# A change to a kernel

A Trainium2 kernel in Tile. Each change is traced through the code before it is run; then its result is given, and at the end why.

## The inputs

From the reference program:

~~~python
D_MODEL = 1024
BATCH = 1
SEQ = 1024
DEPTH = 1
N_HEADS_A = 4
HEAD_DIM_A = 64
W_A = N_HEADS_A * 2 * HEAD_DIM_A
N_HEADS_B = 4
HEAD_DIM_B = D_MODEL // 8
W_B = N_HEADS_B * HEAD_DIM_B
CONV_W = 4
Q_BLOCK = 128
MLSTM_CHUNK = 64
EPS = 1e-6
N_IN = 4 * W_A + 5 * W_B + 2 * N_HEADS_B + 2 * D_MODEL
kernel_name = "hybrid_diffattn_mlstm_gated_merge"
_drawn_inputs = setup_inputs
def setup_inputs(seed: int = 0) -> dict:
    key = jax.random.key(seed)
    ks = jax.random.split(key, 14)
    nrm = jax.random.normal
    x = nrm(ks[0], (BATCH, SEQ, D_MODEL), jnp.float32)
    norm_pre = 1.0 + 0.05 * nrm(ks[1], (DEPTH, D_MODEL), jnp.float32)
    norm_post = 1.0 + 0.05 * nrm(ks[2], (DEPTH, D_MODEL), jnp.float32)
    w_in = nrm(ks[3], (DEPTH, D_MODEL, N_IN), jnp.float32) * D_MODEL ** -0.5
    b_i = 0.1 * nrm(ks[4], (DEPTH, N_HEADS_B), jnp.float32)
    b_f = jnp.linspace(3.0, 6.0, N_HEADS_B, dtype=jnp.float32)[None, :] + 0.01 * nrm(ks[5], (DEPTH, N_HEADS_B), jnp.float32)
    b_if = jnp.concatenate([b_i, b_f], axis=-1)
    conv_qk = nrm(ks[6], (DEPTH, CONV_W, 2 * W_B), jnp.float32) * CONV_W ** -0.5
    lambda_qk = 0.1 * nrm(ks[7], (DEPTH, 4, HEAD_DIM_A), jnp.float32)
    norm_a = 1.0 + 0.05 * nrm(ks[8], (DEPTH, W_A), jnp.float32)
    norm_b = 1.0 + 0.05 * nrm(ks[9], (DEPTH, W_B), jnp.float32)
    w_a = nrm(ks[10], (DEPTH, W_A, D_MODEL), jnp.float32) * W_A ** -0.5
    w_b = nrm(ks[11], (DEPTH, W_B, D_MODEL), jnp.float32) * W_B ** -0.5
    w_out = nrm(ks[12], (DEPTH, D_MODEL, D_MODEL), jnp.float32) * D_MODEL ** -0.5
    return {"x": x, "norm_pre": norm_pre, "norm_post": norm_post, "w_in": w_in,
            "b_if": b_if, "conv_qk": conv_qk, "lambda_qk": lambda_qk,
            "norm_a": norm_a, "norm_b": norm_b, "w_a": w_a, "w_b": w_b, "w_out": w_out}
def setup_inputs(seed=0):
    import zlib
    import numpy as np
    out = dict(_drawn_inputs(seed))
    spreads = {}
    factors = {}
    for name, (base, spread) in spreads.items():
        noise = np.random.default_rng([zlib.crc32(name.encode()), seed]).standard_normal(out[name].shape)
        drawn = base * np.exp(spread * noise) if base else spread * noise
        out[name] = __import__('jax').numpy.asarray(drawn.astype(out[name].dtype))
    for name, factor in factors.items():
        out[name] = (out[name] * factor).astype(out[name].dtype)
    return out
~~~

## The kernel

This version passes the check below.

~~~python
import math
from contextlib import ExitStack
import concourse.bass as bass
import concourse.tile as tile
from concourse import mybir
from concourse._compat import with_exitstack
from concourse.masks import make_identity
F32 = mybir.dt.float32
F32R = mybir.dt.float32r
AF = mybir.ActivationFunctionType
ALU = mybir.AluOpType
PSUM = bass.MemoryType.PSUM
DRAM = bass.MemoryType.DRAM
P = 128
S = 1024
D = 1024
KT = D // P
NT = S // P
EPS = 1e-6
LAM_INIT = 0.8 - 0.6 * math.exp(-0.3 * 0)
NEG = -1.0e30
QA, KA, VA, ZA = 0, 512, 1024, 1536
QB, KB, VB, OB, ZB = 2048, 2560, 3072, 3584, 4096
GATES, GA, GB = 4608, 4616, 5640
NG = 8
CW = 264
WARM = 15
FB = 3
FW = (1.0, 0.6, 1.3, 1.0)
GB_AT = ((), (0, 1), (2, 3), (4, 5, 6, 7))
SUPPLY = (41.0, 51.0, 51.0, 51.0)
@with_exitstack
def kernel_body(
    ctx: ExitStack,
    tc: tile.TileContext,
    x: bass.AP,
    norm_pre: bass.AP,
    norm_post: bass.AP,
    w_in: bass.AP,
    b_if: bass.AP,
    conv_qk: bass.AP,
    lambda_qk: bass.AP,
    norm_a: bass.AP,
    norm_b: bass.AP,
    w_a: bass.AP,
    w_b: bass.AP,
    w_out: bass.AP,
    out: bass.AP,
):
    nc = tc.nc
    cp = ctx.enter_context(tc.tile_pool(name="cp", bufs=1))
    hp = ctx.enter_context(tc.tile_pool(name="hp", bufs=1))
    wp = ctx.enter_context(tc.tile_pool(name="wp", bufs=3))
    pp = ctx.enter_context(tc.tile_pool(name="pp", bufs=4))
    tp = ctx.enter_context(tc.tile_pool(name="tp", bufs=1))
    sp = ctx.enter_context(tc.tile_pool(name="sp", bufs=2))
    dp = ctx.enter_context(tc.tile_pool(name="dp", bufs=1, space=DRAM))
    ps_acc = ctx.enter_context(tc.tile_pool(name="ps_acc", bufs=3, space=PSUM))
    ps_s = ctx.enter_context(tc.tile_pool(name="ps_s", bufs=1, space=PSUM))
    ps_m = ctx.enter_context(tc.tile_pool(name="ps_m", bufs=3, space=PSUM))
    w_in_v = w_in[0].rearrange("(k p) n -> p k n", p=P)
    w_a_v = w_a[0].rearrange("(k p) n -> p k n", p=P)
    w_b_v = w_b[0].rearrange("(k p) n -> p k n", p=P)
    w_out_v = w_out[0].rearrange("(k p) n -> p k n", p=P)
    ordered = [False]
    def pin(ins):
        if ordered[0]:
            tc.keep_in_program_order(ins)
    def mm(*args, **kw):
        pin(nc.tensor.matmul(*args, **kw))
    def tr(**kw):
        pin(nc.tensor.transpose(**kw))
    def acc(name):
        return ps_acc.tile([P, 512], F32, tag="acc", name=name)
    def misc(name):
        return ps_m.tile([P, 512], F32, tag="m", name=name)
    def drain(gen):
        for _ in gen:
            pass
    def load_raw(name, shape, parts):
        raw = wp.tile(shape, F32, tag="raw", name=f"raw_{name}", bufs=2)
        for dst, src in parts:
            nc.sync.dma_start(dst(raw), src)
        return raw
    def split_raw(name, shape, raw, pool=None, tags=("wh", "wl"), bufs=3):
        pool = wp if pool is None else pool
        hi = pool.tile(shape, F32R, tag=tags[0], name=f"wh_{name}", bufs=bufs)
        lo = pool.tile(shape, F32R, tag=tags[1], name=f"wl_{name}", bufs=bufs)
        nc.scalar.copy(hi, raw)
        nc.vector.tensor_sub(lo, raw, hi.bitcast(F32))
        return hi, lo
    def load_split(name, shape, parts, **kw):
        return split_raw(name, shape, load_raw(name, shape, parts), **kw)
    def load_cols(name, view, c0, nk=KT):
        return load_split(
            name, [P, nk, P], [(lambda r: r, view[:, :, c0 : c0 + P])]
        )
    ident = cp.tile([P, P], F32, name="ident")
    make_identity(nc, ident)
    hh = hp.tile([P, KT, S], F32R, tag="hh", name="hh")
    hl = hp.tile([P, KT, S], F32R, tag="hl", name="hl")
    x_tags = ("I", "I", "J", "H")
    x_tiles = []
    def load_x(tt):
        xt = tp.tile([P, D], F32, tag=x_tags[tt % 4], name=f"x_{tt}",
                     bufs=2 if x_tags[tt % 4] == "I" else 1)
        for n0 in range(0, D, 512 if tt == 0 else D):
            n1 = n0 + (512 if tt == 0 else D)
            nc.sync.dma_start(xt[:, n0:n1], x[0, tt * P : (tt + 1) * P, n0:n1])
        x_tiles.append(xt)
    def half_parts(chunk, half):
        ks = slice(half * 4, half * 4 + 4)
        if chunk == 0:
            return CW, [
                (lambda r: r[:, :, 0:NG], w_in_v[:, ks, GATES : GATES + NG]),
                (lambda r: r[:, :, NG:CW], w_in_v[:, ks, VB : VB + 256]),
            ]
        c0 = {1: VB + 256, 2: OB, 3: OB + 256, 4: VA, 5: VA + 256}[chunk]
        return 256, [(lambda r: r, w_in_v[:, ks, c0 : c0 + 256])]
    def load_chunk(chunk, **kw):
        raws = []
        for half in range(2):
            n, parts = half_parts(chunk, half)
            raws.append(load_raw(f"c{chunk}_{half}", [P, 4, n], parts))
        def split():
            return n, [
                split_raw(f"c{chunk}_{half}", [P, 4, n], raws[half], **kw) for half in range(2)
            ]
        return split
    ones = cp.tile([P, P], F32, name="ones")
    nc.vector.memset(ones, 1.0)
    load_x(0)
    wst = cp.tile([P, 1], F32, name="wst")
    nc.scalar.activation(wst, ones[:, 0:1], AF.Square)
    pw = ps_s.tile([P, S], F32, tag="S", name="warm")
    for _ in range(WARM):
        nc.tensor.matmul(pw[:, 0:P], ones, ones, start=True, stop=True)
    npre = tp.tile([P, D], F32, tag="N", name="npre")
    nc.sync.dma_start(npre, norm_pre[0].partition_broadcast(P))
    chunk0 = load_chunk(0)
    load_x(1)
    chunk1 = load_chunk(1, pool=tp, tags=("A", "B"), bufs=2)
    scr = tp.tile([P, S], F32, tag="L", name="scr")
    lqk, lj, rows = scr[:, 0:256], scr[:, 256:320], scr[0:40, 320:448]
    uT, muT, gwT = scr[0:32, 448:576], scr[0:32, 576:832], scr[0:64, 832:960]
    nc.sync.dma_start(rows[0:32, :], conv_qk[0].rearrange("t (b p) -> (t b) p", p=P))
    nc.sync.dma_start(rows[32:36, :], norm_a[0].rearrange("(b p) -> b p", p=P))
    nc.sync.dma_start(rows[36:40, :], norm_b[0].rearrange("(b p) -> b p", p=P))
    bif = cp.tile([P, NG], F32, name="bif")
    nc.sync.dma_start(bif, b_if[0].partition_broadcast(P))
    nc.sync.dma_start(
        lqk, lambda_qk[0].rearrange("a b -> (a b)").partition_broadcast(P)
    )
    mhalf = cp.tile([P, 8], F32, name="mhalf")
    nc.gpsimd.memset(mhalf, -0.5)
    tri = cp.tile([P, P], F32, name="tri")
    nc.gpsimd.affine_select(
        out=tri, in_=ones, pattern=[[1, P]], compare_op=ALU.is_ge, fill=0.0,
        base=0, channel_multiplier=-1,
    )
    mask = cp.tile([P, P], F32, name="mask")
    nc.gpsimd.memset(mask, 0.0)
    nc.gpsimd.affine_select(
        out=mask, in_=mask, pattern=[[1, P]], compare_op=ALU.is_ge, fill=NEG,
        base=0, channel_multiplier=-1,
    )
    def norm_tile(tt):
        xt = x_tiles[tt]
        junk = tp.tile([P, D], F32, tag="K", name=f"xj_{tt}")
        st = sp.tile([P, 3], F32, tag="xst", name=f"xst_{tt}")
        parts = ((0, 512), (512, D)) if tt == 0 else ((0, D),)
        nc.scalar.activation(
            junk[:, : parts[0][1]], xt[:, : parts[0][1]], AF.Square, accum_out=st[:, 0:1]
        )
        if tt == 0:
            nc.vector.tensor_tensor_reduce(
                out=junk[:, 512:], in0=xt[:, 512:], in1=xt[:, 512:], scale=1.0, scalar=0.0,
                op0=ALU.mult, op1=ALU.add, accum_out=st[:, 1:2],
            )
            nc.vector.tensor_add(st[:, 0:1], st[:, 0:1], st[:, 1:2])
        nc.vector.tensor_scalar(st[:, 1:2], st[:, 0:1], 1.0 / D, EPS, ALU.mult, ALU.add)
        nc.gpsimd.tensor_tensor(st[:, 2:3], st[:, 1:2], mhalf[:, 0:1], ALU.pow)
        for n0, n1 in parts:
            nc.vector.scalar_tensor_tensor(
                out=xt[:, n0:n1], in0=xt[:, n0:n1], scalar=st[:, 2:3], in1=npre[:, n0:n1],
                op0=ALU.mult, op1=ALU.mult,
            )
        for half in range(2):
            pt = misc(f"xT_{tt}_{half}")
            for j in range(4):
                tr(
                    out=pt[:, j * P : (j + 1) * P],
                    in_=xt[:, (half * 4 + j) * P : (half * 4 + j + 1) * P],
                    identity=ident,
                )
            dst = (slice(None), slice(half * 4, half * 4 + 4), slice(tt * P, (tt + 1) * P))
            src = pt.rearrange("p (k t) -> p k t", k=4)
            nc.scalar.copy(hh[dst], src)
            nc.vector.tensor_sub(hl[dst], src, hh[dst].bitcast(F32))
    def tok_mm(chunk, tt):
        n, halves = chunk
        ps = acc("tok")
        ts_ = slice(tt * P, (tt + 1) * P)
        seq = [(half, k, i) for half in range(2) for k in range(4) for i in range(3)]
        if tt == 0:
            seq.sort(key=lambda e: (e[0], e[2], e[1]))
        for n_, (half, k, i) in enumerate(seq):
            a, b = ((hh, 0), (hl, 0), (hh, 1))[i]
            mm(
                ps[:, :n], a[:, half * 4 + k, ts_], halves[half][b][:, k, :],
                start=(n_ == 0), stop=(n_ == len(seq) - 1),
            )
            if n_ % 8 == 7:
                yield 0.85
        return ps
    gt = cp.tile([P, NG, NT], F32, name="gt")
    def big(name, shape, dtype=F32):
        return pp.tile(shape, dtype, tag="p", name=name)
    vb = [big(f"vb_{i}", [P, NT, 2, P + 1]) for i in range(2)]
    so = [big(f"so_{i}", [P, NT, 2, P + 1]) for i in range(2)]
    for i in range(2):
        nc.gpsimd.memset(vb[i][:, :, :, P : P + 1], 1.0)
        nc.gpsimd.memset(so[i][:, :, :, P : P + 1], 0.0)
    def tok_pass(ch, chunk, tt):
        ps = yield from tok_mm(chunk, tt)
        src = ps[:, 0:256].rearrange("p (h e) -> p h e", h=2)
        if ch == 0:
            nc.vector.tensor_add(gt[:, :, tt], ps[:, 0:NG], bif)
            nc.vector.tensor_copy(
                vb[0][:, tt, :, 0:P], ps[:, NG:CW].rearrange("p (h e) -> p h e", h=2)
            )
        elif ch == 1:
            nc.scalar.copy(vb[1][:, tt, :, 0:P], src)
        elif ch < 4:
            nc.scalar.activation(so[ch - 2][:, tt, :, 0:P], src, AF.Tanh, scale=0.5)
        else:
            nc.scalar.copy(va[ch - 4][:, tt], src)
    norm_tile(0)
    chunk0 = chunk0()
    for tt in range(NT):
        if tt + 2 < NT:
            load_x(tt + 2)
        if tt + 1 < NT:
            norm_tile(tt + 1)
        if tt == 0:
            chunk1 = chunk1()
        drain(tok_pass(0, chunk0, tt))
        drain(tok_pass(1, chunk1, tt))
    cols = cp.tile([P, 40], F32, name="cols")
    pc = misc("rowsT")
    tr(out=pc[:, 0:40], in_=rows, identity=ident[0:40, 0:40])
    nc.vector.tensor_scalar(cols[:, 0:32], pc[:, 0:32], 0.5, None, ALU.mult)
    nc.vector.tensor_scalar(cols[:, 32:36], pc[:, 32:36], 0.5 * (1.0 - LAM_INIT), None, ALU.mult)
    nc.vector.tensor_scalar(cols[:, 36:40], pc[:, 36:40], 0.5, None, ALU.mult)
    lam_s = cp.tile([P, 4], F32, name="lam_s")
    neglam = cp.tile([P, 1], F32, name="neglam")
    for i in range(2):
        nc.vector.tensor_tensor_reduce(
            out=lj, in0=lqk[:, i * 128 : i * 128 + 64], in1=lqk[:, i * 128 + 64 : i * 128 + 128],
            scale=1.0, scalar=0.0, op0=ALU.mult, op1=ALU.add, accum_out=lam_s[:, i : i + 1],
        )
    nc.scalar.activation(lam_s[:, 2:4], lam_s[:, 0:2], AF.Exp)
    nc.vector.tensor_sub(neglam, lam_s[:, 3:4], lam_s[:, 2:3])
    nc.vector.tensor_scalar(neglam, neglam, -LAM_INIT, None, ALU.add)
    ig = gt[:, 0:4, :].rearrange("p h c -> p (h c)")
    fg = gt[:, 4:8, :].rearrange("p h c -> p (h c)")
    def g32(name, n=32):
        return cp.tile([P, n], F32, name=name)
    ga_abs, ga_y, ga_w, ga_c, lf = (g32(f"gs{i}") for i in range(5))
    nc.vector.scalar_tensor_tensor(out=ga_abs, in0=fg, scalar=-1.0, in1=fg, op0=ALU.mult, op1=ALU.max)
    nc.scalar.activation(ga_y, ga_abs, AF.Exp, scale=-1.0)
    nc.vector.tensor_scalar(ga_w, ga_y, 1.0, None, ALU.add)
    nc.scalar.activation(lf, ga_w, AF.Ln)
    nc.vector.tensor_scalar(ga_c, ga_w, -1.0, None, ALU.add)
    nc.vector.tensor_sub(ga_c, ga_y, ga_c)
    nc.vector.tensor_add(lf, lf, ga_c)
    nc.vector.scalar_tensor_tensor(out=lf, in0=fg, scalar=0.0, in1=lf, op0=ALU.min, op1=ALU.subtract)
    pb = misc("gcum")
    mm(pb[:, 0:32], tri, lf, start=True, stop=True)
    mm(pb[:, 32:64], ones, lf, start=True, stop=True)
    bb = g32("bb", 64)
    nc.vector.tensor_copy(bb, pb[:, 0:64])
    b_c, bL = bb[:, 0:32], bb[:, 32:64]
    u_c = g32("u_c")
    nc.vector.tensor_sub(u_c, ig, b_c)
    pu = misc("uT")
    tr(out=pu[0:32, 0:P], in_=u_c, identity=ident)
    nc.vector.tensor_copy(uT, pu[0:32, 0:P])
    nc.vector.tensor_tensor_scan(
        out=muT[:, 0:P], data0=uT, data1=uT, initial=-3.0e38, op0=ALU.max, op1=ALU.max
    )
    nc.vector.tensor_copy(muT[:, P : 2 * P], muT[:, P - 1 : P].to_broadcast([32, P]))
    pm = misc("mu")
    tr(out=pm[:, 0:32], in_=muT[:, 0:P], identity=ident[0:32, 0:32])
    mm(pm[:, 32:64], muT[:, P : 2 * P], ident[0:32, 0:32], start=True, stop=True)
    mend, mprev, bLmu = g32("mend"), g32("mprev"), g32("bLmu")
    nc.vector.tensor_add(bLmu, bL, pm[:, 32:64])
    for h in range(4):
        hs = slice(h * 8, h * 8 + 8)
        nc.vector.tensor_tensor_scan(
            out=mend[:, hs], data0=bL[:, hs], data1=bLmu[:, hs], initial=0.0,
            op0=ALU.add, op1=ALU.max,
        )
    mend_v = mend.rearrange("p (h c) -> p h c", h=4)
    mprev_v = mprev.rearrange("p (h c) -> p h c", h=4)
    nc.vector.memset(mprev_v[:, :, 0:1], 0.0)
    nc.vector.tensor_copy(mprev_v[:, :, 1:8], mend_v[:, :, 0:7])
    gw = g32("gw", 64)
    gexp = g32("gexp", 96)
    g_c, wi_c = gw[:, 0:32], gw[:, 32:64]
    em_c, wk_c, dec_c = gexp[:, 0:32], gexp[:, 32:64], gexp[:, 64:96]
    nc.vector.tensor_tensor(g_c, mprev, pm[:, 0:32], ALU.max)
    nc.vector.tensor_sub(wi_c, mprev, g_c)
    nc.scalar.activation(wi_c, wi_c, AF.Exp)
    nc.vector.scalar_tensor_tensor(out=em_c, in0=b_c, scalar=-1.0, in1=g_c, op0=ALU.mult, op1=ALU.subtract)
    nc.vector.tensor_sub(dec_c, bL, mend)
    nc.vector.tensor_add(wk_c, u_c, dec_c)
    nc.vector.tensor_add(dec_c, dec_c, mprev)
    nc.scalar.activation(gexp, gexp, AF.Exp)
    nc.vector.tensor_scalar(wk_c, wk_c, P ** -0.5, None, ALU.mult)
    pg = misc("gwT")
    tr(out=pg[0:64, 0:P], in_=gw, identity=ident)
    nc.vector.tensor_copy(gwT, pg[0:64, 0:P])
    gw_d = dp.tile([64, P], F32, name="gw_d")
    nc.sync.dma_start(gw_d, gwT)
    def proj_half(wt, half):
        wh, wl = wt
        ps = acc("proj")
        ts_ = slice(half * 512, half * 512 + 512)
        for k in range(KT):
            for j, (a, b) in enumerate(((wh, hh), (wh, hl), (wl, hh))):
                mm(
                    ps, a[:, k, :], b[:, k, ts_],
                    start=(k == 0 and j == 0), stop=(k == KT - 1 and j == 2),
                )
            if k % 2:
                yield 1.28
        return ps
    y_d = dp.tile([8, P, S], F32, name="y_d")
    def proj_raw(name, col, tag, pad):
        wt = load_cols(name, w_in_v, col)
        dst = tp.tile([P, S + 4], F32, tag=tag, name=f"r_{name}", bufs=2)
        if pad:
            nc.gpsimd.memset(dst[:, 0:3], 0.0)
        o = 3 if pad else 0
        for half in range(2):
            ps = yield from proj_half(wt, half)
            nc.scalar.copy(dst[:, o + half * 512 : o + half * 512 + 512], ps)
        return dst
    def qk_proj(name, qc, kc, pad, res):
        res.append((yield from proj_raw(f"q{name}", qc, "A", pad)))
        res.append((yield from proj_raw(f"k{name}", kc, "B", pad)))
    def qk_proj_b(h, res):
        return qk_proj(f"b{h}", QB + h * P, KB + h * P, True, res)
    def qk_proj_a(h, res):
        return qk_proj(f"a{h}", QA + h * P, KA + h * P, False, res)
    def gate_z(col, head, slot):
        raw, rr, ncol, yt = head
        wt = load_cols(f"z{col}", w_in_v, col)
        ths = []
        for half in range(2):
            ps = yield from proj_half(wt, half)
            th = sp.tile([P, 512], F32, tag="zt", name="zt")
            nc.scalar.activation(th, ps, AF.Tanh, scale=0.5)
            nc.vector.scalar_tensor_tensor(
                out=th, in0=th, scalar=1.0, in1=ps, op0=ALU.add, op1=ALU.mult
            )
            ths.append(th)
            if half == 1:
                continue
            for hf in range(2):
                pt = misc("yT")
                for j in range(4):
                    tr(
                        out=pt[:, j * P : (j + 1) * P], in_=raw[:, hf * 4 + j], identity=ident
                    )
                nc.scalar.activation(
                    yt[:, hf * 512 : hf * 512 + 512], pt, AF.Copy, scale=ncol
                )
        for half in range(2):
            hs = slice(half * 512, half * 512 + 512)
            nc.gpsimd.tensor_mul(yt[:, hs], yt[:, hs], ths[half])
        nc.sync.dma_start(y_d[slot], yt)
    def mlstm_head(h, pads):
        qk = []
        for i, pad in enumerate(pads):
            blk = h + 4 * i
            cv = tp.tile([P, S], F32, tag="CD"[i], name=f"cv{i}_{h}")
            nc.vector.tensor_scalar(cv, pad[:, 0:S], cols[:, blk : blk + 1], None, ALU.mult)
            for t in range(1, 4):
                nc.vector.scalar_tensor_tensor(
                    out=cv, in0=pad[:, t : t + S], scalar=cols[:, t * 8 + blk : t * 8 + blk + 1],
                    in1=cv, op0=ALU.mult, op1=ALU.add,
                )
            th = tp.tile([P, S], F32, tag="E", name=f"th{i}_{h}")
            nc.scalar.activation(th, cv, AF.Tanh)
            nc.vector.scalar_tensor_tensor(
                out=cv, in0=th, scalar=1.0, in1=cv, op0=ALU.add, op1=ALU.mult
            )
            qk.append(cv)
        qc, kc = qk
        dt_ = tp.tile([P, NT, P], F32, tag="F", name=f"dt_{h}")
        nc.sync.dma_start(
            dt_.rearrange("p c t -> p (c t)"),
            gw_d[h * 8 : h * 8 + 8, :].rearrange("a b -> (a b)").partition_broadcast(P),
        )
        qi = tp.tile([P, S], F32, tag="G", name=f"qi_{h}")
        nc.sync.dma_start(
            qi, gw_d[32 + h * 8 : 40 + h * 8, :].rearrange("a b -> (a b)").partition_broadcast(P)
        )
        nc.vector.tensor_sub(dt_, mask.unsqueeze(1).to_broadcast([P, NT, P]), dt_)
        nc.gpsimd.tensor_mul(qi, qi, qc)
        raw = tp.tile([P, NT, P + 1], F32, tag="H", name=f"raw_{h}")
        stb = sp.tile([P, 4, NT], F32, tag="stb", name=f"stb_{h}")
        cn = None
        v_h, so_h = vb[h // 2], so[h // 2]
        for c in range(NT):
            hc = h * 8 + c
            cs = slice(c * P, (c + 1) * P)
            nc.scalar.activation(dt_[:, c], dt_[:, c], AF.Exp, bias=u_c[:, hc : hc + 1])
            pst = misc("sT")
            mm(pst[:, 0:P], kc[:, cs], qc[:, cs], start=True, stop=True)
            sm = sp.tile([P, P], F32, tag="sm", name="sm")
            nc.vector.scalar_tensor_tensor(
                out=sm, in0=pst[:, 0:P], scalar=P ** -0.5, in1=dt_[:, c], op0=ALU.mult, op1=ALU.mult
            )
            pn = misc("num")
            mm(pn[:, 0 : P + 1], sm, v_h[:, c, h % 2, :], start=True, stop=(c == 0))
            if c > 0:
                mm(pn[:, 0 : P + 1], qi[:, cs], cn, start=False, stop=True)
            nc.vector.scalar_tensor_tensor(
                out=raw[:, c], in0=so_h[:, c, h % 2, :], scalar=1.0, in1=pn[:, 0 : P + 1],
                op0=ALU.add, op1=ALU.mult,
            )
            junk = sp.tile([P, P], F32, tag="junk", name="junk")
            nc.scalar.activation(junk, raw[:, c, 0:P], AF.Square, accum_out=stb[:, 1, c : c + 1])
            if c < NT - 1:
                pk = misc("kT")
                tr(out=pk[:, 0:P], in_=kc[:, cs], identity=ident)
                kw = sp.tile([P, P], F32, tag="kw", name="kw")
                nc.scalar.activation(kw, pk[:, 0:P], AF.Copy, scale=wk_c[:, hc : hc + 1])
                pu_ = misc("upd")
                mm(pu_[:, 0 : P + 1], kw, v_h[:, c, h % 2, :], start=True, stop=True)
                cn_new = sp.tile([P, P + 1], F32, tag="cn", name="cn")
                if c == 0:
                    nc.vector.tensor_copy(cn_new, pu_[:, 0 : P + 1])
                else:
                    nc.vector.scalar_tensor_tensor(
                        out=cn_new, in0=cn, scalar=dec_c[:, hc : hc + 1], in1=pu_[:, 0 : P + 1],
                        op0=ALU.mult, op1=ALU.add,
                    )
                cn = cn_new
        hs = slice(h * 8, h * 8 + 8)
        den = raw[:, :, P]
        ss, dd, rr = (stb[:, i, :] for i in range(1, 4))
        nc.vector.scalar_tensor_tensor(
            out=dd, in0=den, scalar=-1.0, in1=em_c[:, hs], op0=ALU.mult, op1=ALU.max
        )
        nc.vector.tensor_tensor(dd, dd, den, ALU.max)
        nc.vector.scalar_tensor_tensor(
            out=dd, in0=dd, scalar=4.0 * EPS, in1=dd, op0=ALU.mult, op1=ALU.mult
        )
        nc.vector.scalar_tensor_tensor(
            out=ss, in0=ss, scalar=1.0 / P, in1=dd, op0=ALU.mult, op1=ALU.add
        )
        nc.gpsimd.tensor_tensor(rr, ss, mhalf, ALU.pow)
        yt = tp.tile([P, S], F32, tag="N", name=f"yb_{h}")
        return finish_head(raw[:, :, 0:P], rr, cols[:, 36 + h : 37 + h], yt)
    def finish_head(raw, rr, ncol, yt):
        for hf in range(2):
            cs = slice(hf * 4, hf * 4 + 4)
            nc.vector.tensor_mul(
                raw[:, cs], raw[:, cs], rr[:, cs].unsqueeze(2).to_broadcast([P, 4, P])
            )
        return raw, rr, ncol, yt
    def build_gm():
        gm = tp.tile([P, S], F32, tag="L", name="gm")
        nc.gpsimd.iota(gm, pattern=[[-1, S]], base=S - P, channel_multiplier=1,
                       allow_small_or_imprecise_dtypes=True)
        nc.gpsimd.tensor_scalar(gm, gm, -2.0, 0.0, ALU.mult, ALU.add)
        nc.gpsimd.affine_select(
            out=gm, in_=gm, pattern=[[-1, S]], compare_op=ALU.is_ge, fill=-1.0e32,
            base=S - P, channel_multiplier=1,
        )
        return gm
    h0, h1 = slice(0, 64), slice(64, 128)
    def stacks(h, qk):
        qs = [tp.tile([P, S], F32R, tag="CD"[c], name=f"qs{c}_{h}") for c in range(2)]
        khh = [tp.tile([P, S], F32R, tag="EF"[c], name=f"khh{c}_{h}") for c in range(2)]
        kll = [tp.tile([P, S], F32R, tag="GH"[c], name=f"kll{c}_{h}") for c in range(2)]
        tmp = tp.tile([P, S], F32R, tag="J", name=f"qtmp_{h}")
        q, k = (t[:, 0:S] for t in qk)
        nc.scalar.copy(qs[0][h0, :], q[h0, :])
        nc.scalar.copy(tmp[h1, :], q[h1, :])
        nc.vector.tensor_sub(tmp[h0, :], q[h0, :], qs[0][h0, :].bitcast(F32))
        nc.vector.tensor_sub(qs[1][h1, :], q[h1, :], tmp[h1, :].bitcast(F32))
        nc.sync.dma_start(qs[0][h1, :].bitcast(F32), tmp[h0, :].bitcast(F32))
        nc.sync.dma_start(qs[1][h0, :].bitcast(F32), tmp[h1, :].bitcast(F32))
        for c, hr in ((0, h0), (1, h1)):
            nc.scalar.copy(khh[c][hr, :], k[hr, :])
            nc.vector.tensor_sub(kll[c][hr, :], k[hr, :], khh[c][hr, :].bitcast(F32))
        for kk in (khh, kll):
            nc.sync.dma_start(kk[0][h1, :].bitcast(F32), kk[0][h0, :].bitcast(F32))
            nc.sync.dma_start(kk[1][h0, :].bitcast(F32), kk[1][h1, :].bitcast(F32))
        return qs, khh, kll
    def attn_head(h, stk, gm, after, res):
        if h > 0:
            nc.gpsimd.tensor_scalar(gm, gm, 0.25, 0.0, ALU.mult, ALU.add)
        qs, khh, kll = stk
        raw = tp.tile([P, NT, P], F32, tag="N", name=f"oa_{h}")
        sth = sp.tile([P, 5, NT], F32, tag="sth", name=f"sth_{h}")
        live = {}
        def score(i, c):
            nk = (i + 1) * P
            if c == 0:
                live[i] = [sp.tile([P, 4], F32, tag="ast", name="ast")]
            st = live[i][0]
            pss = ps_s.tile([P, S], F32, tag="S", name="S")
            for n0 in range(0, nk, 512):
                n1 = min(nk, n0 + 512)
                lhs = qs[c][:, i * P : (i + 1) * P]
                mm(pss[:, n0:n1], lhs, khh[c][:, n0:n1], start=True, stop=False)
                mm(pss[:, n0:n1], lhs, kll[c][:, n0:n1], start=False, stop=True)
            pr = tp.tile([P, S], F32, tag="IJ"[c], name=f"p{c}", bufs=2 - c)
            nm = st[:, c : c + 1]
            nc.vector.tensor_tensor_reduce(
                out=pr[:, :nk], in0=pss[:, :nk], in1=gm[:, (7 - i) * P : S],
                scale=-0.125, scalar=3.0e38, op0=ALU.add, op1=ALU.min, accum_out=nm,
            )
            nc.scalar.activation(
                pr[:, :nk], pr[:, :nk], AF.Exp, bias=nm, scale=-1.0,
                accum_out=sth[:, c, i : i + 1],
            )
            live[i].append(pr)
        def combine(i):
            nk = (i + 1) * P
            st, p0, p1 = live[i]
            nc.vector.reciprocal(st[:, 2:3], sth[:, 1, i : i + 1])
            nc.vector.scalar_tensor_tensor(
                out=st[:, 3:4], in0=sth[:, 0, i : i + 1], scalar=st[:, 2:3], in1=neglam,
                op0=ALU.mult, op1=ALU.mult,
            )
            nc.vector.scalar_tensor_tensor(
                out=p0[:, :nk], in0=p1[:, :nk], scalar=st[:, 3:4], in1=p0[:, :nk],
                op0=ALU.mult, op1=ALU.add,
            )
        def turn(i):
            p0 = live[i][1]
            pT = tp.tile([P, NT, P], F32, tag="K", name="pT")
            live[i] = pT
            for j0 in range(0, i + 1, 4):
                j1 = min(i + 1, j0 + 4)
                pt = misc("pT")
                for j in range(j0, j1):
                    tr(
                        out=pt[:, (j - j0) * P : (j - j0 + 1) * P],
                        in_=p0[:, j * P : (j + 1) * P], identity=ident,
                    )
                nc.scalar.copy(
                    pT[:, j0:j1], pt[:, 0 : (j1 - j0) * P].rearrange("p (j t) -> p j t", t=P)
                )
        def weigh(i):
            pT = live.pop(i)
            pv = misc("pv")
            for j in range(i + 1):
                mm(
                    pv[:, 0:P], pT[:, j], va[h // 2][:, j, h % 2, :], start=(j == 0), stop=(j == i)
                )
            nc.scalar.activation(raw[:, i], pv[:, 0:P], AF.Square, accum_out=sth[:, 2, i : i + 1])
            nc.scalar.copy(raw[:, i], pv[:, 0:P])
        for i in range(NT + 1):
            w = i + FB
            if i < NT:
                score(i, 0)
                yield w * FW[0]
                score(i, 1)
                combine(i)
                if i == NT - 1:
                    after()
                yield w * FW[1]
            if i > 0:
                turn(i - 1)
                yield w * FW[2]
                weigh(i - 1)
                yield w * FW[3]
        l0, ss, dd, rr = sth[:, 0, :], sth[:, 2, :], sth[:, 3, :], sth[:, 4, :]
        nc.vector.scalar_tensor_tensor(out=dd, in0=l0, scalar=EPS, in1=l0, op0=ALU.mult, op1=ALU.mult)
        nc.vector.scalar_tensor_tensor(
            out=ss, in0=ss, scalar=1.0 / P, in1=dd, op0=ALU.mult, op1=ALU.add
        )
        nc.gpsimd.tensor_tensor(rr, ss, mhalf, ALU.pow)
        res.append(
            finish_head(raw, rr, cols[:, 32 + h : 33 + h], raw.rearrange("p c t -> p (c t)"))
        )
    def run_tok(ch):
        chunk = load_chunk(ch)()
        if ch >= 4:
            va.append(big(f"va_{ch}", [P, NT, 2, P]))
        for tt in range(NT):
            yield from tok_pass(ch, chunk, tt)
    mr = {}
    gates = {}
    def gate(name, gcol, d, tg):
        wt = load_cols(f"{name}g{d}", w_in_v, gcol + d * P)
        for half in range(2):
            ps = yield from proj_half(wt, half)
            nc.scalar.activation(tg[:, half * 512 : half * 512 + 512], ps, AF.Tanh, scale=0.5)
        gates[name, d] = tg
    def gate_b(d):
        if d < 4:
            if d % 2 == 0:
                mr[d // 2] = big(f"m_{d // 2}", [P, 2, S])
            tg = mr[d // 2][:, d % 2, :]
        else:
            tg = tp.tile([P, S], F32, tag="AABB"[d - 4], name=f"gb_{d}", bufs=2)
        yield from gate("b", GB, d, tg)
    fill = []
    def pull(due):
        while due > 0 and fill:
            try:
                due -= next(fill[0])
            except StopIteration:
                fill.pop(0)
        return due
    def weave(chain, supply):
        total = sum((i + FB) * f for i in range(NT + 1) for n, f in enumerate(FW)
                    if (i < NT if n < 2 else i > 0))
        due = 0.0
        for want in chain:
            due = pull(due + want * supply / total)
    va = []
    nxt = []
    drain(qk_proj_b(0, nxt))
    drain(run_tok(2))
    for h in range(4):
        yt = mlstm_head(h, nxt)
        nxt = []
        drain(qk_proj_b(h + 1, nxt) if h < 3 else qk_proj_a(0, nxt))
        drain(gate_z(ZB + h * P, yt, 4 + h))
        if h == 0:
            drain(run_tok(3))
        if h == 2:
            drain(run_tok(4))
    gm = build_gm()
    ordered[0] = True
    stk = stacks(0, nxt)
    for h in range(4):
        yt, nxt = [], []
        if h < 3:
            qk_gen = qk_proj_a(h + 1, nxt)
            fill.append(qk_gen)
        if h == 0:
            fill.append(run_tok(5))
        else:
            fill += [gate_b(d) for d in GB_AT[h]]
        def after():
            nonlocal stk
            while qk_gen in fill:
                pull(0.01)
            if h < 3:
                stk = stacks(h + 1, nxt)
        weave(attn_head(h, stk, gm, after, yt), SUPPLY[h])
        fill.insert(0, gate_z(ZA + h * P, yt[0], h))
    while fill:
        pull(1.0)
    ordered[0] = False
    for i in (2, 3):
        mr[i] = big(f"m_{i}", [P, 2, S])
    def split_y(name, slot, tags):
        res = []
        for h in range(4):
            src = wp.tile([P, S], F32, tag="raw", name=f"{name}_{h}", bufs=2)
            nc.sync.dma_start(src, y_d[slot + h])
            y_hi = tp.tile([P, S], F32R, tag=tags[h], name=f"{name}h_{h}", bufs=tbufs[tags[h]])
            y_lo = tp.tile([P, S], F32R, tag=tags[4 + h], name=f"{name}l_{h}", bufs=tbufs[tags[4 + h]])
            nc.scalar.copy(y_hi, src)
            nc.vector.tensor_sub(y_lo, src, y_hi.bitcast(F32))
            res.append((y_hi, y_lo))
        return res
    tbufs = {t: (2 if t in "ABI" else 1) for t in "ABCDEFGHIJKLMN"}
    def merge_pass(name, w_v, slot, tags, first):
        wts = {}
        def gate_a(d):
            if d < 8 and not first:
                drain(gate("a", GA, d, tp.tile([P, S], F32, tag="CD"[d % 2], name="gat")))
        def merge(d):
            if d % 2 == 0:
                wts[d // 2] = load_split(
                    f"{name}w{d}", [P, 4, 256],
                    [(lambda r: r, w_v[:, :, d * P : d * P + 256])],
                )
            wh, wl = wts[d // 2]
            tg = gates.pop((name, d))
            md = mr[d // 2][:, d % 2, :]
            dc = slice((d % 2) * P, (d % 2) * P + P)
            for half in range(2):
                hs = slice(half * 512, half * 512 + 512)
                ps = acc("mrg")
                for kt in range(4):
                    y_hi, y_lo = ys[kt]
                    for j, (a, b) in enumerate(((wh, y_hi), (wh, y_lo), (wl, y_hi))):
                        mm(
                            ps, a[:, kt, dc], b[:, hs],
                            start=(kt == 0 and j == 0), stop=(kt == 3 and j == 2),
                        )
                nc.vector.scalar_tensor_tensor(
                    out=(md if first else tg)[:, hs], in0=tg[:, hs], scalar=1.0, in1=ps,
                    op0=ALU.add, op1=ALU.mult,
                )
                if not first:
                    nc.vector.tensor_add(md[:, hs], md[:, hs], tg[:, hs])
        gate_a(0)
        ys = split_y(f"y{name}", slot, tags)
        for d in range(8):
            gate_a(d + 1)
            merge(d)
    merge_pass("b", w_b_v, 4, "CDEFGHNK", True)
    merge_pass("a", w_a_v, 0, "AABBIIJL", False)
    mh = hp.tile([P, KT, S], F32R, tag="hh", name="mh")
    ml = hp.tile([P, KT, S], F32R, tag="hl", name="ml")
    for d in range(8):
        src = mr[d // 2][:, d % 2, :]
        nc.scalar.copy(mh[:, d], src)
        nc.vector.tensor_sub(ml[:, d], src, mh[:, d].bitcast(F32))
    npost = tp.tile([P, D], F32, tag="K", name="npost")
    nc.sync.dma_start(npost, norm_post[0].partition_broadcast(P))
    orow = [big(f"o_{i}", [P, 2, D]) for i in range(4)]
    ssq = cp.tile([P, NT, 4], F32, name="ssq")
    for cc in range(4):
        c0 = cc * 256
        halves = [
            load_split(
                f"o{cc}_{k}", [P, 4, 256],
                [(lambda r: r, w_out_v[:, k * 4 : k * 4 + 4, c0 : c0 + 256])],
            )
            for k in range(2)
        ]
        for tt in range(NT):
            ts_ = slice(tt * P, (tt + 1) * P)
            ps = acc("out")
            for kt in range(KT):
                wh, wl = halves[kt // 4]
                for i, (a, b) in enumerate(((mh, wh), (mh, wl), (ml, wh))):
                    mm(
                        ps[:, 0:256], a[:, kt, ts_], b[:, kt % 4, :],
                        start=(kt == 0 and i == 0), stop=(kt == KT - 1 and i == 2),
                    )
            junk = sp.tile([P, 512], F32, tag="zt", name="oj")
            nc.scalar.activation(
                junk[:, 0:256], ps[:, 0:256], AF.Square, scale=D ** -0.5,
                accum_out=ssq[:, tt, cc : cc + 1],
            )
            orr = orow[tt // 2][:, tt % 2, :]
            nc.vector.tensor_mul(orr[:, c0 : c0 + 256], ps[:, 0:256], npost[:, c0 : c0 + 256])
            if cc == 0:
                nc.gpsimd.tensor_scalar(
                    ssq[:, tt, 0:1], ssq[:, tt, 0:1], 1.0, 4.0 * EPS, ALU.mult, ALU.add
                )
            else:
                nc.gpsimd.tensor_add(ssq[:, tt, 0:1], ssq[:, tt, 0:1], ssq[:, tt, cc : cc + 1])
            if cc == 3:
                st = sp.tile([P, 3], F32, tag="ost", name="ost")
                nc.gpsimd.tensor_tensor(st[:, 2:3], ssq[:, tt, 0:1], mhalf[:, 0:1], ALU.pow)
                xr = tp.tile([P, D], F32, tag="EF"[tt % 2], name="xr")
                nc.sync.dma_start(xr, x[0, ts_, :])
                for n0 in range(0, D, 512):
                    ns = slice(n0, n0 + 512)
                    nc.vector.scalar_tensor_tensor(
                        out=orr[:, ns], in0=orr[:, ns], scalar=st[:, 2:3], in1=xr[:, ns],
                        op0=ALU.mult, op1=ALU.add,
                    )
                    nc.sync.dma_start(out[0, ts_, ns], orr[:, ns])
_INS = ["x", "norm_pre", "norm_post", "w_in", "b_if", "conv_qk", "lambda_qk",
        "norm_a", "norm_b", "w_a", "w_b", "w_out"]
_OUTS = [((1, S, D), "float32")]
def kernel(**inputs):
    import numpy as _np
    import concourse.bacc as _bacc
    import concourse.tile as _tile
    from concourse import mybir as _mybir
    from concourse.bass_utils import run_bass_kernel_spmd as _run
    nc = _bacc.Bacc("TRN2", target_bir_lowering=False, num_devices=1)
    arrays, args = {}, []
    for name in _INS:
        a = _np.ascontiguousarray(inputs[name])
        arrays[f"in_{name}_dram"] = a
        args.append(nc.dram_tensor(f"in_{name}_dram", a.shape, _mybir.dt.from_np(a.dtype), kind="ExternalInput").ap())
    for i, (shape, dtype) in enumerate(_OUTS):
        dt = _mybir.dt.from_np(_np.dtype(dtype))
        args.append(nc.dram_tensor(f"out_{i}_dram", shape, dt, kind="ExternalOutput").ap())
    with _tile.TileContext(nc) as tc:
        kernel_body(tc, *args)
    r = _run(nc, [arrays], core_ids=[0])
    return r.results[0]["out_0_dram"]
~~~

## The check

Each version is built for the chip and then run in the instruction-level simulator with its race detector on. The run must end, and the outputs must be finite and agree with the reference within bounds. A version can fail by a data race, a semaphore race, a deadlock, NaN or inf, wrong values, a read of memory that it has not written, or a refusal by the build. The simulator fills memory that was never written with NaN and refuses most reads of bytes that still belong to an earlier tile. Tile gives a tile its slot at its first write; tiles of one tag take their slots in the order in which the code first writes them, while other ready work may be reordered; a deadlock over slots is found when the kernel is built.

## Change 1, to the kernel above

~~~diff
--- before.py
+++ after.py
@@ -25,7 +25,8 @@
 NG = 8
 CW = 264
 WARM = 15
-FB = 3
+FB = 5
+LAST = 14
 FW = (1.0, 0.6, 1.3, 1.0)
 GB_AT = ((), (0, 1), (2, 3), (4, 5, 6, 7))
 SUPPLY = (41.0, 51.0, 51.0, 51.0)
@@ -354,20 +355,10 @@
         return qk_proj(f"b{h}", QB + h * P, KB + h * P, True, res)
     def qk_proj_a(h, res):
         return qk_proj(f"a{h}", QA + h * P, KA + h * P, False, res)
-    def gate_z(col, head, slot):
+    def gate_z(col, head, slot, early=False):
         raw, rr, ncol, yt = head
         wt = load_cols(f"z{col}", w_in_v, col)
-        ths = []
-        for half in range(2):
-            ps = yield from proj_half(wt, half)
-            th = sp.tile([P, 512], F32, tag="zt", name="zt")
-            nc.scalar.activation(th, ps, AF.Tanh, scale=0.5)
-            nc.vector.scalar_tensor_tensor(
-                out=th, in0=th, scalar=1.0, in1=ps, op0=ALU.add, op1=ALU.mult
-            )
-            ths.append(th)
-            if half == 1:
-                continue
+        def flip():
             for hf in range(2):
                 pt = misc("yT")
                 for j in range(4):
@@ -377,6 +368,19 @@
                 nc.scalar.activation(
                     yt[:, hf * 512 : hf * 512 + 512], pt, AF.Copy, scale=ncol
                 )
+        if early:
+            flip()
+        ths = []
+        for half in range(2):
+            ps = yield from proj_half(wt, half)
+            th = sp.tile([P, 512], F32, tag="zt", name="zt")
+            nc.scalar.activation(th, ps, AF.Tanh, scale=0.5)
+            nc.vector.scalar_tensor_tensor(
+                out=th, in0=th, scalar=1.0, in1=ps, op0=ALU.add, op1=ALU.mult
+            )
+            ths.append(th)
+            if half == 0 and not early:
+                flip()
         for half in range(2):
             hs = slice(half * 512, half * 512 + 512)
             nc.gpsimd.tensor_mul(yt[:, hs], yt[:, hs], ths[half])
@@ -410,7 +414,7 @@
         )
         nc.vector.tensor_sub(dt_, mask.unsqueeze(1).to_broadcast([P, NT, P]), dt_)
         nc.gpsimd.tensor_mul(qi, qi, qc)
-        raw = tp.tile([P, NT, P + 1], F32, tag="H", name=f"raw_{h}")
+        raw = tp.tile([P, NT, P + 1], F32, tag="K", name=f"raw_{h}")
         stb = sp.tile([P, 4, NT], F32, tag="stb", name=f"stb_{h}")
         cn = None
         v_h, so_h = vb[h // 2], so[h // 2]
@@ -569,7 +573,7 @@
             nc.scalar.activation(raw[:, i], pv[:, 0:P], AF.Square, accum_out=sth[:, 2, i : i + 1])
             nc.scalar.copy(raw[:, i], pv[:, 0:P])
         for i in range(NT + 1):
-            w = i + FB
+            w = share(i)
             if i < NT:
                 score(i, 0)
                 yield w * FW[0]
@@ -615,6 +619,8 @@
             tg = tp.tile([P, S], F32, tag="AABB"[d - 4], name=f"gb_{d}", bufs=2)
         yield from gate("b", GB, d, tg)
     fill = []
+    def share(i):
+        return i + FB if i < NT else LAST
     def pull(due):
         while due > 0 and fill:
             try:
@@ -623,11 +629,24 @@
                 fill.pop(0)
         return due
     def weave(chain, supply):
-        total = sum((i + FB) * f for i in range(NT + 1) for n, f in enumerate(FW)
+        total = sum(share(i) * f for i in range(NT + 1) for n, f in enumerate(FW)
                     if (i < NT if n < 2 else i > 0))
         due = 0.0
         for want in chain:
             due = pull(due + want * supply / total)
+    tbufs = {t: (2 if t in "ABI" else 1) for t in "ABCDEFGHIJKLMN"}
+    def split_y(name, slot, tags):
+        res = []
+        for h in range(4):
+            src = wp.tile([P, S], F32, tag="raw", name=f"{name}_{h}", bufs=2)
+            nc.sync.dma_start(src, y_d[slot + h])
+            y_hi = tp.tile([P, S], F32R, tag=tags[h], name=f"{name}h_{h}", bufs=tbufs[tags[h]])
+            y_lo = tp.tile([P, S], F32R, tag=tags[4 + h], name=f"{name}l_{h}", bufs=tbufs[tags[4 + h]])
+            nc.scalar.copy(y_hi, src)
+            nc.vector.tensor_sub(y_lo, src, y_hi.bitcast(F32))
+            res.append((y_hi, y_lo))
+        return res
+    ys_b = []
     va = []
     nxt = []
     drain(qk_proj_b(0, nxt))
@@ -636,7 +655,11 @@
         yt = mlstm_head(h, nxt)
         nxt = []
         drain(qk_proj_b(h + 1, nxt) if h < 3 else qk_proj_a(0, nxt))
-        drain(gate_z(ZB + h * P, yt, 4 + h))
+        gz = gate_z(ZB + h * P, yt, 4 + h, early=h == 3)
+        if h == 3:
+            fill.append(gz)
+        else:
+            drain(gz)
         if h == 0:
             drain(run_tok(3))
         if h == 2:
@@ -659,6 +682,8 @@
                 pull(0.01)
             if h < 3:
                 stk = stacks(h + 1, nxt)
+            else:
+                ys_b.extend(split_y("yb", 4, "CDEFGHLJ"))
         weave(attn_head(h, stk, gm, after, yt), SUPPLY[h])
         fill.insert(0, gate_z(ZA + h * P, yt[0], h))
     while fill:
@@ -666,19 +691,7 @@
     ordered[0] = False
     for i in (2, 3):
         mr[i] = big(f"m_{i}", [P, 2, S])
-    def split_y(name, slot, tags):
-        res = []
-        for h in range(4):
-            src = wp.tile([P, S], F32, tag="raw", name=f"{name}_{h}", bufs=2)
-            nc.sync.dma_start(src, y_d[slot + h])
-            y_hi = tp.tile([P, S], F32R, tag=tags[h], name=f"{name}h_{h}", bufs=tbufs[tags[h]])
-            y_lo = tp.tile([P, S], F32R, tag=tags[4 + h], name=f"{name}l_{h}", bufs=tbufs[tags[4 + h]])
-            nc.scalar.copy(y_hi, src)
-            nc.vector.tensor_sub(y_lo, src, y_hi.bitcast(F32))
-            res.append((y_hi, y_lo))
-        return res
-    tbufs = {t: (2 if t in "ABI" else 1) for t in "ABCDEFGHIJKLMN"}
-    def merge_pass(name, w_v, slot, tags, first):
+    def merge_pass(name, w_v, ys, first):
         wts = {}
         def gate_a(d):
             if d < 8 and not first:
@@ -710,12 +723,11 @@
                 if not first:
                     nc.vector.tensor_add(md[:, hs], md[:, hs], tg[:, hs])
         gate_a(0)
-        ys = split_y(f"y{name}", slot, tags)
         for d in range(8):
             gate_a(d + 1)
             merge(d)
-    merge_pass("b", w_b_v, 4, "CDEFGHNK", True)
-    merge_pass("a", w_a_v, 0, "AABBIIJL", False)
+    merge_pass("b", w_b_v, ys_b, True)
+    merge_pass("a", w_a_v, split_y("ya", 0, "AABBIIKN"), False)
     mh = hp.tile([P, KT, S], F32R, tag="hh", name="mh")
     ml = hp.tile([P, KT, S], F32R, tag="hl", name="ml")
     for d in range(8):
~~~

### Trace

1. Hunks, in order.
- `FB` goes 3→5, and `LAST = 14` is new: pacing only.
- `gate_z` gets `early`. `flip()` (two `yT` PSUM tiles of tag m, writes to `yt`) runs before the projections when early, else after half 0.
- mLSTM `raw` moves from tag H to tag K.
- `w = share(i)`, and `total` uses the same function.
- `tbufs` and `split_y` move up, and `ys_b` is new.
- Head 3's `gate_z` goes into `fill` instead of being drained.
- `after()` at h=3 runs `split_y("yb", 4, "CDEFGHLJ")`.
- `merge_pass` takes `ys`. The a pass uses "AABBIIKN", and its split now precedes `gate_a(0)`.

2. Names. `attn_head` calls `share`, which is defined before the first `weave`. `split_y` reads `tbufs`, defined just above it. `ys_b` exists before `after()` runs. `after` at h=3 still reads `qk_gen`, bound at h=2 and already gone from `fill`. No name is missing.

3. Tag K sizes. `raw` is 8·129·4 = 4128 B, against 4096 B for `pT` and the junk tile. K's slot grows to 4128 B and H's falls to 4096 B, so the total is unchanged.

4. Does `raw` in K cross another K tile? For h=0..2, `gate_z` is drained before the next `mlstm_head`, so the transposes of `raw_h` come before the first write of `raw_{h+1}`. `raw_3` stays until the deferred `flip()`. The next K tile is `pT`, written in `turn(0)` at i=1. At h=0, `fill` is [gz, qk_gen, run_tok(5)] and the first yield follows `score(0,0)`. There due = 5·41/total > 0, so gz starts: weights, `flip()`, two k steps. Both flips precede `turn(0)`. The order is right.

5. `stacks(0)` writes C, D, E, F, G, H and J before gz starts. Does gz need any of those? It reads `raw_3` (K), `cols` and `yt` (N). The move out of H matters because `kll1` takes H. With K no conflict remains. `rr` was consumed in `finish_head`.

6. Tag N: `yb_3` is first written in `flip()`, and `oa_0` in `weigh(0)`, so first writes are in order. But gz may be unfinished at `weigh(0)`. Total: sum of i+5 for i=0..7 is 68, ·1.6 = 108.8; i=1..7 is 63·2.3 = 144.9; the last trip is 14·2.3 = 32.2. That makes 285.9, and 41/285.9 = 0.1434. Before `weigh(0)` the weights are 5·1.6 + 6·2.9 = 25.4, due 3.64, so three gz yields of 1.28 have been taken out of eight. So `oa_0`'s ACT write precedes gz's end in the code while waiting for `yb_3`'s release.

7. Can that wait close a cycle? Only matmuls and transposes are pinned. ACT work is not, so the gz Tanh may go ahead of the blocked Square. The PE must not be stuck before gz's matmuls. `pv` of `weigh(0)` holds one of three m slots, and `pv` of `weigh(1)` (i=2) a second. The `pT` PSUM tile of `turn(1)` uses the free one and is released by its copy into K; K is freed by `weigh(0)`'s matmuls, already issued. Cumulative weights are 8, 31.4, 58.7 after i=0,1,2, then +12.8 = 71.5 before `turn(2)`. Due is 10.2536 against 8·1.28 = 10.24, so the ninth `next` runs gz's tail before `turn(2)`. Thin by 0.014, so test the other side: were the tail later, `turn(2)` would still have the third slot and copy out, and `weigh(2)` would fill it. The yields between would already finish gz before `turn(3)` asks for one. No PE instruction ahead of gz's matmuls needs `oa_0`.

8. gz's other resources: `zt` has two slots and exactly two `ths`; acc has three slots, drained by Tanh and the multiply; `wh`/`wl` have three. None depends on the attention head's N tile. gz completes, its store reads `yt`, and N is released.

9. Heads 1 to 3 with the non-early flip: factor 51/285.9 = 0.1784. The flip comes once due exceeds 5.12, at weight 28.7, in the yield after `weigh(0)` (31.4). One m slot is held by `pv`, and two remain for `yT`, whose copies write the old `oa` in place and do not await the new one. gate_z needs weight 57.4 and ends in the yield after `weigh(1)` (58.7), before `turn(2)`. Again one slot was always free.

10. Does pacing leave projections late? At h=0, gz+qk = 30.72. Before `after()` the weight is 206.9+12 = 218.9, due 31.4. The loop `while qk_gen in fill` forces it in any case. `run_tok(5)` is left about half done, goes second in `fill` at h=1, and ends there well before head 2 reads `va[1]`. Its `va.append` happened after ch 4's, so the indices hold.

11. `split_y("yb")` at h=3, i=7. C..H hold `qs`, `khh`, `kll` of head 3, whose last readers are the matmuls of `score(7,*)`, already emitted. L holds `gm`, last read by the reductions there. J holds p1, last read by `combine(7)`, which precedes `after()`. No later `score` exists. The eight slots free without help from later instructions.

12. Its sources: y_d[4..7]. Slot 7 is stored by gz during h=0, slots 4..6 earlier. `y_d` is a DRAM tile, so Tile orders load after store. The two `raw` slots pass in order; later `gate_b` weight loads wait only for copies that depend on earlier PE work, so pinned matmuls behind them do proceed.

13. Do later tiles take the yb slots before merge b? gate_b uses A, B and p; the last `turn(7)` uses K, `weigh` uses N. `gat` uses C/D, first written after all merge b reads in program order. L and J are not rewritten by ya any more.

14. ya: "AABB" held gb_4..7, read by merge b, fully emitted before `split_y("ya")` is evaluated. I's last holders are p0 tiles. K is `pT`, weighed. N is `oa_3`, stored by the last gate_z in `while fill`. Having `split_y` ahead of `gate_a(0)` places its `raw` tiles first, but they wait only on merge b work whose own loads come earlier. Buffer counts match: two for A, B, I.

15. Values: `flip` and projection write separate data, and the multiply comes after both. y hi/lo pairs keep their indices; operands stay F32R. `npost` in K and `xr` in E/F come after their readers. Arithmetic is unchanged.

16. Weighing: the riskiest access is `oa_0`'s write into N while `yb_3` is half built, a slot deadlock candidate. It is closed by `flip()` before the first yield and by ps_m's `bufs=3`, which leaves a slot while two `pv` tiles wait. No fault was found; the forecast is a pass, with residual doubt on the slot pacing.

Verdict before the run: it passes the check (chance of passing: 85 in 100).

### Result

The version passed the check.

## Why change 1 passed

A near version deadlocked:

~~~text
DeadlockException: Deadlock detected!
Tile wh_c5_0_3469 (needed by I-3471, InstTensorCopy from kernel.py::90) is waiting for a slot of tag 'wh' of pool 'wp' (bufs=3); all of that tag's slots are held by wh_ka1_3351, wh_qa1_3216, wh_z4480_3064.
Tile kll1_0_3037 (needed by I-3048, InstTensorTensor from kernel.py::502) is waiting for a slot of tag 'H' of pool 'tp' (bufs=1); all of that tag's slots are held by raw_3_2755.
Tile raw_z1536_3684 (needed by I-3685, InstDMACopy from kernel.py::84) is waiting for a slot of tag 'raw' of pool 'wp' (bufs=2); all of that tag's slots are held by raw_c5_0_3465, raw_c5_1_3467.
[cut]
~~~

From that version to this one (the hunks that bear on the fault; 2 others are left out):

~~~diff
--- before.py
+++ after.py
@@ -356,18 +356,8 @@
     def qk_proj_a(h, res):
         return qk_proj(f"a{h}", QA + h * P, KA + h * P, False, res)
-    def gate_z(col, head, slot):
+    def gate_z(col, head, slot, early=False):
         raw, rr, ncol, yt = head
         wt = load_cols(f"z{col}", w_in_v, col)
-        ths = []
-        for half in range(2):
-            ps = yield from proj_half(wt, half)
-            th = sp.tile([P, 512], F32, tag="zt", name="zt")
-            nc.scalar.activation(th, ps, AF.Tanh, scale=0.5)
-            nc.vector.scalar_tensor_tensor(
-                out=th, in0=th, scalar=1.0, in1=ps, op0=ALU.add, op1=ALU.mult
-            )
-            ths.append(th)
-            if half == 1:
-                continue
+        def flip():
             for hf in range(2):
                 pt = misc("yT")
@@ -379,4 +369,17 @@
                     yt[:, hf * 512 : hf * 512 + 512], pt, AF.Copy, scale=ncol
                 )
+        if early:
+            flip()
+        ths = []
+        for half in range(2):
+            ps = yield from proj_half(wt, half)
+            th = sp.tile([P, 512], F32, tag="zt", name="zt")
+            nc.scalar.activation(th, ps, AF.Tanh, scale=0.5)
+            nc.vector.scalar_tensor_tensor(
+                out=th, in0=th, scalar=1.0, in1=ps, op0=ALU.add, op1=ALU.mult
+            )
+            ths.append(th)
+            if half == 0 and not early:
+                flip()
         for half in range(2):
             hs = slice(half * 512, half * 512 + 512)
@@ -412,5 +415,5 @@
         nc.vector.tensor_sub(dt_, mask.unsqueeze(1).to_broadcast([P, NT, P]), dt_)
         nc.gpsimd.tensor_mul(qi, qi, qc)
-        raw = tp.tile([P, NT, P + 1], F32, tag="H", name=f"raw_{h}")
+        raw = tp.tile([P, NT, P + 1], F32, tag="K", name=f"raw_{h}")
         stb = sp.tile([P, 4, NT], F32, tag="stb", name=f"stb_{h}")
         cn = None
@@ -653,5 +656,5 @@
         nxt = []
         drain(qk_proj_b(h + 1, nxt) if h < 3 else qk_proj_a(0, nxt))
-        gz = gate_z(ZB + h * P, yt, 4 + h)
+        gz = gate_z(ZB + h * P, yt, 4 + h, early=h == 3)
         if h == 3:
             fill.append(gz)
~~~

The riskiest place is head 3's `raw`, which stays live when its `gate_z` goes into `fill`, while the attention head pins its PE work.

In the near version `raw_3` sat in tag H. The message shows `kll1_0_3037` waiting for H, held by `raw_3_2755`. `stacks(0, nxt)` writes kll1, and `score(0, 1)` needs it. The transposes that free `raw_3` came only after the first projection half, behind those pinned matmuls. The wh and raw waits in the message are likely the queue behind that cycle.

The version that passed makes two edits here, and neither was run alone. `tag="K"` takes `raw_3` out of the way of `stacks`. `early=h == 3` puts `flip()` in gz's first resumption, after `score(0, 0)` and ahead of `score(0, 1)` and `turn(0)`, which takes K for `pT`. The early flip with `raw_3` still in H might therefore have broken the printed cycle as well, since its transposes would precede `score(0, 1)`. With K but a late flip (not run), the flip needs due above 5.12, weight 35.7, while `weigh(0)` is issued by 31.4 and needs `pT`: likely another cycle.

The rule comes from the code and the message: a one-slot tile must be released by work that precedes, in pinned PE order, whatever pinned instruction needs the next tile of that tag.

On a chip. No chip run of this version is shown, and a pass in the simulator leaves that open.

The trace in hindsight. The forecast was right. Steps 4 and 5 decided it: K instead of H keeps `raw_3` clear of `kll1`, and gz starts, with its flip, before `turn(0)`. Recounted: 108.8 + 144.9 + 32.2 = 285.9, 41/285.9 = 0.1434, 71.5 gives 10.2536 against 10.24, and `after()` comes at 218.9, due 31.4 against 30.72. Step 16 ranks tag N highest; the near run failed at H, which step 5 had closed in one line. The pass settles step 7's thin pacing doubt about slots at build time.

To carry over. When a consumer is deferred into pinned, interleaved work, check for each one-slot tile it still holds that its last reads are issued before the first pinned instruction needing that tag's next tile.
